# A change to a kernel

A Trainium2 kernel in raw Bass. Each change is traced through the code before it is run; then its result is given, and at the end why.

## The inputs

From the reference program:

~~~python
D_MODEL = 1024
BATCH = 1
SEQ = 256
DEPTH = 2
DEC_BATCH = 1
DEC_SEQ = 512
PAST_LEN = 128
N_MEM = 256
HY_WIDTH = 512
HY_CONV = 3
HY_EMB = 33
HY_BANDS = (HY_EMB - 1) // 2
HY_ORDER = 64
HY_DECAY_TARGET = 1e-2
HY_FAST_PCT = 0.3
HY_SLOW_PCT = 1.5
SSM_WIDTH = 512
SSM_HEAD_DIM = 64
SSM_HEADS = SSM_WIDTH // SSM_HEAD_DIM
SSM_GROUPS = 2
SSM_STATE = 128
SSM_CONV = 5
SSM_CHUNK = 128
BC_WIDTH = SSM_GROUPS * SSM_STATE
XBC_WIDTH = SSM_WIDTH + 2 * BC_WIDTH
MIX_WIDTH = HY_WIDTH + SSM_WIDTH
IN_WIDTH = 3 * HY_WIDTH + SSM_WIDTH + XBC_WIDTH + 2 * SSM_HEADS
XA_HEADS = 4
XA_HEAD_DIM = D_MODEL // XA_HEADS
D_FF = 4 * D_MODEL
EPS = 1e-5
kernel_name = "hyena_ssd_parallel_encoder"
f32 = jnp.float32
~~~

The reference program's inputs, by name, type and shape:

~~~text
x_prompt: float32 [1, 256, 1024]
x_sample: float32 [1, 512, 1024]
mem_prompt: float32 [1, 256, 1024]
mem_sample: float32 [1, 256, 1024]
norm_mix: float32 [2, 1024]
w_in: float32 [2, 1024, 3088]
hy_conv_w: float32 [2, 3, 1536]
hy_conv_b: float32 [2, 1536]
hy_fw1: float32 [2, 33, 64]
hy_fb1: float32 [2, 64]
hy_fw2: float32 [2, 64, 64]
hy_fb2: float32 [2, 64]
hy_fw3: float32 [2, 64, 1024]
hy_fb3: float32 [2, 1024]
hy_sin_freq: float32 [2, 64]
hy_bias: float32 [2, 512]
hy_norm: float32 [2, 512]
ssm_conv_w: float32 [2, 5, 1024]
ssm_conv_b: float32 [2, 1024]
ssm_dt_bias: float32 [2, 2, 8]
ssm_A_log: float32 [2, 2, 8]
ssm_D: float32 [2, 8]
ssm_norm: float32 [2, 512]
w_out: float32 [2, 1024, 1024]
norm_xattn: float32 [2, 1024]
norm_mem: float32 [2, 1024]
w_q: float32 [2, 1024, 1024]
w_kv: float32 [2, 1024, 2048]
w_o: float32 [2, 1024, 1024]
norm_mlp: float32 [2, 1024]
w_up: float32 [2, 1024, 4096]
w_down: float32 [2, 4096, 1024]
norm_final: float32 [1024]
~~~

## The kernel

This version passes the check below. Parts that the changes do not touch are left out, as marked.

~~~python
from contextlib import ExitStack
import numpy as np
import concourse.bass as bass
from concourse import mybir
F32 = mybir.dt.float32
F32R = mybir.dt.float32r
ALU = mybir.AluOpType
ACT = mybir.ActivationFunctionType
AX = mybir.AxisListType
P = 128
DEPTH = 2
D = 1024
KT = D // P
LP, LS = 256, 512
T = LP + LS
TT = T // P
# ... lines 17 to 25 left out
EPS = 1e-5
NEG = -1e30
SEQS = ((0, 2), (2, 6))
SEGS = ((0, LP), (LP, T))
C_IN, C_GATE, C_OUT, C_V0, C_K, C_V1, C_Q, C_O, C_MLP = 0, 20, 24, 32, 36, 44, 48, 56, 64
CH = C_MLP + 16 * QUARTERS
AHEAD = 2
T_IN, T_OUT, T_K, T_Q, T_O, T_MLP = 0, 20, 28, 36, 44, 52
TILES = T_MLP + 64
# ... lines 35 to 38 left out
for _name, _n in (("g_next", 8), ("g_xa", 8), ("g_mem", 8), ("g_mlp", 8), ("hcw", 36), ("hcb", 12),
                  ("scw", 40), ("scb", 8), ("hbias", 4), ("hnorm", 4), ("snorm", 4), ("fb1", 1),
                  ("fb2", 1), ("freq", 1), ("dtb", 16), ("alog", 16), ("D", 8), ("fw1", 64), ("fw2", 64),
                  ("wdt", 128)):
    PAR[_name] = _off
    _off += _n
NPAR = _off
CONST = {n: i * P for i, n in enumerate(("ident", "upper", "lower", "maskf", "maskb", "ones"))}
CONST["alt"] = 6 * P
CONST["g_first"] = CONST["alt"] + 1
# ... lines 49 to 55 stand in the diff
for _ in range(3):
    _m, _e = np.frexp(_rest)
    _part = float(np.ldexp(np.round(_m * 2 ** 9) / 2 ** 9, _e)) if len(PI_PARTS) < 2 else float(np.float32(_rest))
    PI_PARTS.append(_part)
    _rest -= _part
ROUND = 1.5 * 2 ** 23
# ... lines 62 to 64 left out
        self.eng, self.sem, self.base, self.n = eng, sem, 0, 0
# ... lines 66 to 69 left out
def build_trunk(nc, xT, memT, wstream, dft, fw3, params, consts, yT):
    ctx = ExitStack()
    with ctx:
        def sem(name):
            return ctx.enter_context(nc.semaphore(name))
        BASE = 16512
        TB = 4 * KT * T
# ... lines 77 to 90 left out
        X = place("X", [P, KT, T], oX)
        A_hi, A_lo = place("A_hi", [P, KT, T], oA, F32R), place("A_lo", [P, KT, T], oA + TB, F32R)
        B_hi, B_lo = place("B_hi", [P, KT, T], oB, F32R), place("B_lo", [P, KT, T], oB + TB, F32R)
        raw = place("raw", [P, AHEAD, D], oRAW)
        whi, wlo = place("whi", [P, 2, D], oHI, F32R), place("wlo", [P, 2, D], oLO, F32R)
        cst = small("cst", [P, NCONST])
        par = small("par", [P, NPAR])
        wdt2 = small("wdt2", [P, KT, 2, 16], F32R)
        rbc = small("rbc", [P, T])
        acc = small("acc", [P, T + 6])
# ... lines 101 to 103 left out
        rcol, rmem = small("rcol", [P, 8]), small("rmem", [P, 4])
# ... lines 105 to 157 left out
        mem_sq, mem_acc = rbc[:, 0:M2], rmem_bc[:, :]
# ... lines 159 to 161 left out
        itab = place("itab", [P, 3, D], oB + 24576)
# ... lines 163 to 169 left out
        xa, xb, xm = (A_hi, A_lo), (B_hi, B_lo), (m_hi, m_lo)
        G = [ctx.enter_context(nc.psum_tensor(f"G{i}", [P, 1024], F32)) for i in range(2)]
        M = [ctx.enter_context(nc.psum_tensor(f"M{i}", [P, 1024], F32)) for i in range(2)]
        PS, OUT_BANKS = (G[0], G[1], M[0]), (0, 1, 2, 1, 0, 1, 0, 1)
        MB = [M[0][:, 0:512], M[0][:, 512:1024], M[1][:, 0:512], M[1][:, 512:1024]]
        GB = [G[0][:, 0:512], G[0][:, 512:1024], G[1][:, 0:512], G[1][:, 512:1024]]
        def c_(name, a=0, b=P):
            o = CONST[name]
            return cst[:, o + a:o + b]
        def par_(name, i=0, n=1, rows=P):
# ... lines 180 to 188 stand in the diff
        fw3_in, out_done = sem("fw3_in"), sem("out_done")
# ... lines 190 to 195 stand in the diff
        sq_done, acc_step = sem("square_done"), sem("acc_step")
        xg_mix, xg_att, xg_mlp = sem("xg_mix"), sem("xg_att"), sem("xg_mlp")
        st_sum, st_var, st_std, st_rc, st_bc, st_rbc = (sem(n) for n in (
            "stat_sum", "stat_var", "stat_std", "stat_rcol", "stat_bc", "stat_rbc"))
        pre_sq = sem("pre_square")
# ... lines 201 to 229 left out
        NORMS = 5
# ... lines 231 to 246 left out
        B_BANKS = (MB[0], MB[1], MB[0])
        def ring_value(L, n):
            if n == N_FEAT:
                return L * 64 + 16
            return L * (64 if n % 2 == 0 else 48) + 16 * ((n - N_FWD) // 2 + (2 if n % 2 == 0 else 1))
# ... lines 252 to 264 stand in the diff
                        c = L * CH + i * AHEAD + (first + s)
                        sp.wait_ge(hi_done, c * 2 + 2)
                        sp.dma_start(raw[:, s, :], wstream[c + AHEAD]).then_inc(raw_in[s], 16)
            with sp.Fori(0, DEPTH) as L:
                sp.dma_start(ring[0:33, 0, 0:T], dft[N_FEAT][0:33, 0:T]).then_inc(ring_in[0], 16)
                chunks(L, 0, C_GATE + 2)
                sp.wait_ge(psum_free, L * TILES + 20 + 2)
                sp.dma_start(fw3_fwd, fw3[L][0:66, 0:HY]).then_inc(fw3_in, 16)
                sp.dma_start(fw3_bwd, fw3[L][0:66, HY:D]).then_inc(fw3_in, 16)
                sp.dma_start(acc[64:66, 0:T], dft[N_FEAT][64:66, 0:T]).then_inc(fw3_in, 16)
                for k in range(2):
                    c = L * CH + C_GATE + 2 + k
                    if k == 1:
                        sp.wait_ge(chunk_used, L * CH + (C_GATE + 2))
                        for n in range(3):
                            sp.dma_start(win[:, n, :], dft[N_WIN + n]).then_inc(win_in, 16)
                    sp.wait_ge(hi_done, c * 2 + 2)
                    sp.dma_start(raw[:, k, :], wstream[c + AHEAD]).then_inc(raw_in[k], 16)
                for n in range(N_FWD, N_INV):
                    u = n - 2
                    if n == N_FWD:
                        sp.wait_ge(off_add, L * 8 + 8)
                    elif u in (N_FWD, N_FWD + 1, N_FWD + 3):
                        sp.wait_ge(fk_mm, L * 12 + (2, 4, None, 8)[u - N_FWD])
                    elif u == N_FWD + 2:
                        sp.wait_ge(fw_mm, L * 6 + 2)
                    sp.dma_start(ring[:, n % 2, :], dft[n]).then_inc(ring_in[n % 2], 16)
                    if n == N_FWD + 3:
                        sp.wait_ge(ys_t, L * TT + TT)
                        for i in range(3):
                            sp.dma_start(itab[:, i, :], dft[N_INV + i]).then_inc(itab_in, 16)
                for k in range(KT):
                    c = L * CH + C_OUT + k
                    sp.wait_ge(hi_done, c * 2 + 2)
                    sp.dma_start(raw[:, k % AHEAD, :], wstream[c + AHEAD]).then_inc(raw_in[k % AHEAD], 16)
                    if k < 2:
                        sp.wait_ge(fw_mm, L * 6 + 6)
                    else:
                        sp.wait_ge(m_lod, L * KT + k - 1)
                    sp.dma_start(mraw[:, k % 2, :], memT[k * P:(k + 1) * P, :]).then_inc(mem_in[k % 2], 16)
                chunks(L, C_V0, CH - C_V0)
                sp.wait_ge(xg_mix, L * KT + 2 * KT)
                sp.dma_start(par[:, :], params[L + 1]).then_inc(s_par, 16)
            for k in range(KT):
                sp.wait_ge(out_r, k + 1)
                sp.dma_start(yT[k * P:(k + 1) * P, :], outs[:, k, :]).then_inc(out_done, 16)
# ... lines 311 to 355 stand in the diff
                act.wait_ge(s_par, L * 16 + 16)
                act.activation(wdt2[:, :, 0, :], par_("wdt", 0, 128).rearrange("p (k c) -> p k c", k=KT),
                               ACT.Copy).then_inc(wdt_h, 1)
                act.activation(negA[:, :], par_("alog", 0, 16), ACT.Exp).then_inc(wdt_h, 1)
                for j in range(20):
                    high_part(L, C_IN + j)
                    if j == 8:
                        act.wait_ge(cum_t, L + 1)
                        act.activation(cumT[:, :, :], MB[2][:, 128:384].rearrange("p (d l) -> p d l", d=2),
                                       ACT.Copy).then_inc(cum_hi, 1)
                    if j == 0:
                        std(L * NORMS + 1, TT, True)
                    if j in (6, 7):
                        for t in ((0, 1, 2, 3), (4, 5))[j - 6]:
                            act.wait_ge(x_t, L * 9 + (t + 1))
                            act.activation(xtok[:, t, :], MB[t % 4], ACT.Copy).then_inc(x_c, 1)
                    if j < 8:
                        dst = xsf[:, j, :] if j < 4 else bcf[:, j - 4, :]
                        act.wait_ge(conv_x, L * 8 + (j + 1))
                        act.activation(dst[:, 0:LP], tap[j % 2][:, 0:LP], ACT.Silu).then_inc(silu_d, 1)
                        act.activation(dst[:, LP:T], tap[j % 2][:, LP + 2:T + 2], ACT.Silu).then_inc(silu_d, 1)
                    if j == 2:
                        act.wait_ge(f_arg, L * 2 + 1)
                        act.activation(acc[0:64, 0:T], acc[0:64, 0:T], ACT.Sin).then_inc(f_sin, 1)
                    if j == 4:
# ... lines 381 to 383 left out
                        act.activation(acc[0:64, 0:T], acc[0:64, 0:T], ACT.Sin).then_inc(f_sin, 1)
# ... lines 385 to 389 left out
                    if j >= 8:
# ... lines 391 to 394 left out
                        act.activation(cbs[:, n % 2, :], MB[0][:, 0:P], ACT.Copy).then_inc(cb_c, 1)
                        t, g = n // 2, n % 2
                        for d in range(2):
                            for h in range(4):
                                ins = act.activation(expd[2 * (n % 2) + d][:, h, :], MB[2 + d][:, h * P:(h + 1) * P], ACT.Exp,
                                                     bias=ncum[:, d, t, 4 * g + h:4 * g + h + 1])
                            ins.then_inc(ssd_e, 1)
                def copy_b(i):
                    act.wait_ge(x_t, L * 9 + (7 + i))
                    act.activation(btok[:, 2 * i:2 * i + 2, :, :], B_BANKS[i].rearrange("p (t g n) -> p t g n", t=2, g=2),
                                   ACT.Copy).then_inc(x_c, 1)
                def first_state(s):
                    act.wait_ge(st_mm, L * 8 + (s + 1))
                    act.activation(hst[:, STEPS[s][0], :], S_BANK, ACT.Copy).then_inc(h_up, 1)
                def gates(t):
                    if t < TT - 1:
                        act.wait_ge(gate_mm, L * (TT - 1) + (t + 1))
                    else:
                        act.wait_ge(chunk_used, L * CH + (C_GATE + 4))
                    act.activation(gate[:, t, :], gate_bank(t), ACT.Silu, scale=rcol[:, t:t + 1]).then_inc(gate_ev, 1)
                def copy_z(t):
                    act.wait_ge(z_t, L * TT + t + 1)
                    act.activation(ztok[:, t, :], MB[t % 4], ACT.Copy).then_inc(z_c, 1)
                def copy_k(j, part):
                    act.wait_ge(fk_mm, L * 12 + (2 * j + part + 1))
                    act.activation(sp_(TILE_ORDER[j], part), K_BANKS[j % 2][part], ACT.Copy).then_inc(k_cp, 1)
                def scale_y(t):
                    act.activation(ysum[:, t, :], ysum[:, t, :], ACT.Copy, scale=stat[:, 2, t:t + 1]).then_inc(ys_n, 1)
                def copy_y(t):
                    act.wait_ge(ys_t, L * TT + t + 1)
                    act.activation(ysf[:, :, t * P:(t + 1) * P], Y_BANKS[t % 2].rearrange("p (j t) -> p j t", j=4),
                                   ACT.Copy).then_inc(ys_c, 1)
                def copy_odd(n, dst, banks):
                    half = dst.shape[2]
                    for j in range(4):
# ... lines 430 to 433 left out
                        act.activation(dst[:, j, :], banks[j][:, half:2 * half], ACT.Copy).then_inc(q_cp, 1)
# ... lines 435 to 459 left out
                act.activation(stat[:, 1, 0:TT], stat[:, 3, 0:TT], ACT.Sqrt).then_inc(ys_q, 1)
# ... lines 461 to 478 left out
                act.activation(acc[0:1, 0:HY], GB[2][0:1, :], ACT.Copy).then_inc(nyq, 1)
                act.activation(acc[32:33, 0:HY], GB[3][0:1, :], ACT.Copy).then_inc(nyq, 1)
                act.wait_ge(ys_c, L * TT + TT)
                for j in range(4):
                    act.activation(A_hi[:, j, :], ysf[:, j, :], ACT.Copy, scale=par_("snorm", j)).then_inc(ys_hi, 1)
                for j in range(2, 6):
                    for part in range(2):
                        copy_k(j, part)
                act.wait_ge(raw_in[0], L * (CH // AHEAD * 16) + 16 * ((C_OUT + 2) // AHEAD + 1))
# ... lines 488 to 494 stand in the diff
                for n, (a, b) in ((0, SEGS[0]), (4, SEGS[1])):
                    if n:
                        copy_odd(1, q_sample, INV_SAMPLE)
                    for j in range(4):
                        act.wait_ge(yh_r, L * 8 + (n + j + 1))
                        act.activation(yh_sq[j][:, a:b], yf[:, j, a:b], ACT.Square).then_inc(yh_s, 1)
                std(L * NORMS + 2)
                for j in range(4):
                    act.wait_ge(yh_n, L * 4 + j + 1)
                    act.activation(A_hi[:, 4 + j, :], yf[:, j, :], ACT.Copy).then_inc(yh_hi, 1)
                for m in range(KT):
                    if m:
                        high_part(L, C_OUT + m)
                    gained(m, (psum_free, L * TILES + (T_OUT + m + 3)), B_hi, par_("g_xa", m), L * 24 + m)
                    act.wait_ge(mem_in[m % 2], L * 64 + 16 * (m // 2 + 1))
                    act.activation(m_hi[:, m, :], mraw[:, m % 2, :], ACT.Copy, scale=par_("g_mem", m)).then_inc(m_hid, 1)
# ... lines 511 to 513 left out
                for m in range(16):
                    high_part(L, C_V0 + m)
                    if m in (3, 15):
                        h = m // 15
                        if h == 0:
                            std(L * NORMS + 3, 4)
                            act.wait_ge(st_rc, L * NORMS + 3)
                        for t in range(4):
                            act.activation(vt[:, t, h * 512:(h + 1) * 512], MB[t], ACT.Copy,
                                           scale=rmem[:, t:t + 1]).then_inc(v_ev, 1)
                def exps(h):
                    for i in range(3):
# ... lines 526 to 528 left out
                        for t in (2 * i, 2 * i + 1):
                            act.activation(prob[h % 2][:, t, :], sc_bank(t), ACT.Exp, bias=stat[:, 2, t:t + 1],
                                           scale=1.0 / 16.0, accum_out=stat[:, 3, t:t + 1]).then_inc(p_exp, 1)
# ... lines 532 to 538 left out
                for h in range(XH):
                    for i in range(3):
# ... lines 541 to 543 left out
                        act.activation(probT[h % 2][:, :, i * 256:(i + 1) * 256],
                                       tr_bank(i).rearrange("p (k t) -> p k t", k=2), ACT.Copy).then_inc(p_tc, 1)
                    if h + 1 < XH:
                        exps(h + 1)
                    for i in range(2):
                        act.wait_ge(o_mm, L * 8 + (2 * h + i + 1))
                        act.activation(B_hi[:, 2 * h + i, :], G[i][:, 256:1024], ACT.Copy).then_inc(o_hi, 1)
                for m in range(KT):
                    high_part(L, C_O + m)
                    gained(m, (psum_free, L * TILES + (T_O + m + 3)), A_hi, par_("g_mlp", m), L * 24 + (8 + m))
                def mlp_up(Lq, Lt, Lh, q0):
                    for m in range(8):
                        s = (m + 2) % AHEAD
                        act.wait_ge(raw_in[s], Lq * (16 // AHEAD) + 16 * ((m + 2) // AHEAD + 1))
                        split(s, Lq + m)
                        if q0 and m == 0:
                            std(L * NORMS + 5, TT, True)
                        act.wait_ge(psum_free, Lt + (m + 3))
                        act.activation(hidf[m % 2][:, :], relu[m % 2][:, :], ACT.Square).then_inc(h_sq, 1)
                        act.wait_ge(h_sq, Lh + (m + 1))
                        act.activation(B_hi[:, m, :], hidf[m % 2][:, :], ACT.Copy).then_inc(h_hi, 1)
# ... lines 565 to 573 stand in the diff
                with act.Fori(1, QUARTERS - 1) as q:
                    Lq = L * CH + q * 16 + C_MLP
                    mlp_up(Lq, L * TILES + q * 16 + T_MLP, L * 32 + q * 8, False)
# ... lines 577 to 583 stand in the diff
            if n:
                pe.wait_ge(cb_c, L * 12 + n)
                pe.wait_ge(ssd_e, L * 24 + 2 * n)
            else:
                pe.wait_ge(wide_r, L * 2 + 2)
                pe.wait_ge(tab_r, L * 3 + 3)
# ... lines 590 to 618 left out
        def _(pe):
            mm, turn = pe.matmul, pe.transpose
            def three(out, a_hi, a_lo, b_hi, b_lo, start, stop):
                mm(out, a_hi, b_hi, start=start, stop=False)
                mm(out, a_hi, b_lo, start=False, stop=False)
# ... lines 624 to 630 stand in the diff
                for k in range(*ks):
                    if k in (0, 4):
                        half_in(c, slot, k // 4)
                    if hook is not None and k in (hook_at or (4,)):
                        hook()
                    if ready is not None:
                        pe.wait_ge(ready[0], ready[1] + (k + 1))
                    w_hi, w_lo = (w[:, slot, k * P:(k + 1) * P] for w in (whi, wlo))
                    if aside:
                        w_hi, w_lo = (w[:, k * P:(k + 1) * P] for w in (wxh, wxl))
                    for w, parts in ((w_hi, src), (w_lo, src[:1])):
                        for a, b in cols:
                            out = PS[tp][:, 256 + a:256 + b] if len(cols) == 2 else PS[tp][:, 512:1024]
                            for p in parts:
                                last = mm(out, w, p[:, k, a:b], start=(k == 0 and w is w_hi and p is parts[0]),
                                          stop=(k == KT - 1 and w is w_lo))
                    if k == 3:
                        last.then_inc(half_used, 1)
                if ks[1] == KT:
                    last.then_inc(chunk_used, 1)
            def stat_sum(cols=TT, squares=acc, bank=MB[0]):
                for t in range(cols):
                    last = mm(bank[:, t:t + 1], squares[:, t * P:(t + 1) * P], c_("ones", 0, 1), start=True, stop=True)
                last.then_inc(st_sum, 1)
            def stat_bcast(value, r, cols=TT, dst=M[1][:, 256:1024]):
                pe.wait_ge(st_rc, value)
                for t in range(cols):
# ... lines 658 to 665 stand in the diff
                    if i == 1:
                        pe.wait_ge(s_par, L * 16 + 16)
                        pe.wait_ge(ring_in[0], ring_value(L, N_FEAT))
                        pe.wait_ge(st_rbc, L * 4 + 1)
                        wgt, src_ = par_("fw1", 0, P, 33), ring[0:33, 0, :]
                    else:
                        pe.wait_ge(f_sin, L * 2 + 1)
                        wgt, src_ = par_("fw2", 0, P, 64), acc[0:64, :]
                    for a, b in SEGS:
                        last = mm(M[1][:, 256 + a:256 + b], wgt, src_[:, a:b], start=True, stop=True)
                    last.then_inc(f_mm, 1)
                project(0, (xg_mix, L * KT))
# ... lines 678 to 688 stand in the diff
                pe.wait_ge(wdt_l, L + 1)
                for a, b in SEGS:
                    for k in range(KT):
                        both = wdt2[:, k, :, :].rearrange("p h c -> p (h c)")
                        mm(M[0][0:32, 256 + a:256 + b], both, A_hi[:, k, a:b], start=(k == 0), stop=False)
                        last = mm(M[0][0:32, 256 + a:256 + b], both, A_lo[:, k, a:b], start=False, stop=(k == KT - 1))
                last.then_inc(dt_p, 1)
                project(4)
                pe.wait_ge(dt_f, L + 1)
                hidden(2)
                for t in range(TT):
                    last = mm(MB[0][:, t * 16:(t + 1) * 16], dtf[0:32, t * P:(t + 1) * P], c_("stack", 0, 16)[0:32, :],
                              start=True, stop=True)
                last.then_inc(dt_t, 1)
                project(5)
# ... lines 704 to 707 left out
                project(6)
# ... lines 709 to 720 left out
                mm(MB[3][:, 0:96], c_("ones"), dA[:, :, :, :], start=True, stop=True).then_inc(cum_mm, 1)
# ... lines 722 to 772 left out
                pe.wait_ge(psum_free, L * TILES + 20 + 2)
                for i in range(4):
                    for h in range(2):
                        half_in(L * CH + (C_GATE + i), i % 2, h)
                    for t in range(TT):
                        for kk in range(2):
                            if t == TT - 1 and kk == 1:
                                last_g.then_inc(half_used, 1)
# ... lines 781 to 787 left out
                        if t == TT - 1:
                            last_g.then_inc(chunk_used, 1)
# ... lines 790 to 931 left out
                def values(h):
                    for i in range(4):
                        c = (C_V0, C_V1)[h] + i
                        for kk in range(2):
# ... lines 936 to 944 left out
                            if kk == 0:
                                last.then_inc(half_used, 1)
                        last.then_inc(chunk_used, 1)
# ... lines 948 to 950 left out
                pe.wait_ge(psum_free, L * TILES + T_K + 2)
# ... lines 952 to 957 left out
                for j in range(8):
# ... lines 959 to 965 left out
                    if j == 6:
                        pe.wait_ge(st_rbc, L * 4 + 3)
                        pe.wait_ge(psum_free, L * TILES + T_Q + 2 + 2)
                        scores(pe, L, 0)
                for h in range(XH):
                    if h == 0:
                        pe.wait_ge(psum_free, L * TILES + T_O + 2)
# ... lines 973 to 986 left out
                    for i in range(2):
# ... lines 988 to 990 left out
                        for sq_, (a, b) in enumerate(SEGS):
                            for kt in range(2):
                                last = mm(G[i][:, 256 + a:256 + b], vt[:, 2 * sq_ + kt, c0:c0 + P],
# ... lines 994 to 996 left out
                tile(L * CH + C_O, 0, L * TILES + T_O, 0, xb, (o_lo, L * 8))
                tile(L * CH + C_O + 1, 1, L * TILES + T_O + 1, 1, xb)
                with pe.Fori(1, KT // 2) as i:
                    for s in range(2):
                        tile(L * CH + i * 2 + (C_O + s), s, L * TILES + i * 2 + (T_O + s), s, xb)
                def up(c, t, first):
                    for m in range(8):
                        hook = (lambda: stat_bcast(L * NORMS + 5, rcol)) if first and m == 1 else None
                        tile(c + m, m % 2, t + m, m % 2, xa, (xg_mlp, L * KT) if first and m == 0 else None, hook)
                        if first and m == 0:
                            pe.wait_ge(acc_step, L * 24 + 17)
                            stat_sum()
                def down(c, t, h):
                    for m in range(8):
                        tile(c + (8 + m), m % 2, t + (8 + m), m % 2, xb, (h_lo, h) if m == 0 else None)
                up(L * CH + C_MLP, L * TILES + T_MLP, True)
                down(L * CH + C_MLP, L * TILES + T_MLP, L * 32)
                for q in range(1, QUARTERS):
# ... lines 1015 to 1022 stand in the diff
            link = ch.link
            tt, ts, stt = dve.tensor_tensor, dve.tensor_scalar, dve.scalar_tensor_tensor
            def f(ap):
                return ap.bitcast(F32)
            def variance(value, cols=TT, scale=1.0 / D, bank=MB[0]):
                dve.wait_ge(st_sum, value)
                ts(stat[:, 0, 0:cols], bank[:, 0:cols], scale, EPS, ALU.mult, ALU.add).then_inc(st_var, 1)
            def one_over(value, r, cols=TT):
                dve.wait_ge(st_std, value)
                dve.reciprocal(r[:, 0:cols], stat[:, 1, 0:cols]).then_inc(st_rc, 1)
                dve.wait_ge(st_rc, value)
            def spread(value, dst, src=M[1][:, 256:1024]):
                dve.tensor_copy(dst[:, 0:src.shape[1]], src).then_inc(st_rbc, 1)
                dve.wait_ge(st_rbc, value)
            def statistics(value, spreads):
                variance(value)
                one_over(value, rcol)
                dve.wait_ge(st_bc, value)
                spread(spreads, rbc)
            def add_square(n, m):
                dve.wait_ge(sq_done, n + 1)
                if m == 0:
                    dve.tensor_copy(acc[:, 0:T], sq[:, 0:T]).then_inc(acc_step, 1)
# ... lines 1046 to 1070 stand in the diff
                if m < KT - 1:
                    link(ins)
# ... lines 1073 to 1078 stand in the diff
                dve.wait_ge(wdt_h, L * 2 + 2)
                tt(wdt2[:, :, 1, :], par_("wdt", 0, 128).rearrange("p (k c) -> p k c", k=KT), f(wdt2[:, :, 0, :]),
                   ALU.subtract).then_inc(wdt_l, 1)
                for i in range(2):
                    link(dve.memset(pad[i][:, 0:2], 0.0))
                    link(dve.memset(pad[i][:, 2 + LP:4 + LP], 0.0))
                    link(dve.memset(pad[i][:, 4 + T:6 + T], 0.0))
                def conv(j, i, taps, w, bias, dst, unpadded=None):
                    dve.wait_ge(chunk_used, L * CH + (j + 1))
                    p = pad[i]
                    link(tt(p[:, 2:2 + LP], G[j % 2][:, 256:512], rbc[:, 0:LP], ALU.mult))
                    tt(p[:, 4 + LP:4 + T], G[j % 2][:, 512:1024], rbc[:, LP:T], ALU.mult).then_inc(psum_free, 1)
                    dve.wait_ge(psum_free, L * TILES + (j + 3))
                    n, first = T + 2, 2 - taps // 2
                    link(ts(dst[:, 0:n], p[:, first:first + n], w(0), bias, ALU.mult, ALU.add))
                    for k in range(1, taps):
                        if unpadded is not None and k == taps - 1:
                            for (a, b), gap in ((SEGS[0], 0), (SEGS[1], 2)):
                                link(stt(out=unpadded[:, a:b], in0=p[:, first + k + a + gap:first + k + b + gap], scalar=w(k),
                                         in1=dst[:, a + gap:b + gap], op0=ALU.mult, op1=ALU.add))
                            continue
                        ins = stt(out=dst[:, 0:n], in0=p[:, first + k:first + k + n], scalar=w(k), in1=dst[:, 0:n],
# ... lines 1101 to 1115 left out
                def project(j):
                    if j < 8:
                        if j >= 2:
                            dve.wait_ge(silu_d, L * 16 + 2 * (j - 1))
                        conv(j, j % 2, 5, lambda k: par_("scw", 5 * j + k), par_("scb", j), tap[j % 2])
                        return
                    if j in (8, 9):
                        dve.wait_ge(silu_d, L * 16 + 2 * (j - 1))
                    n = j - 8
                    i = (4 + n // 2 if n % 2 == 0 else 8 + n // 2) if n < 8 else n - 8
                    conv(j, j % 2, 3, lambda k: par_("hcw", 3 * i + k), par_("hcb", i), tap[j % 2],
                         x0f[:, n - 8, :] if n >= 8 else None)
                    if n < 8 and n % 2:
                        z = zf[:, n // 2, :]
                        link(tt(z[:, 0:LP], tap[0][:, 0:LP], tap[1][:, 0:LP], ALU.mult))
                        tt(z[:, LP:T], tap[0][:, LP + 2:T + 2], tap[1][:, LP + 2:T + 2], ALU.mult).then_inc(z_rdy, 1)
                        dve.wait_ge(z_rdy, L * 4 + (n // 2 + 1))
# ... lines 1133 to 1138 left out
                tt(dtf[0:32, :], M[0][0:32, 256:1024], rbc[0:32, :], ALU.mult).then_inc(dt_f, 1)
# ... lines 1140 to 1173 left out
                dve.tensor_copy(mask_r[:, :, :].rearrange("p d l -> p (d l)"), c_("maskf", 0, 2 * P)).then_inc(tab_r, 1)
                dve.tensor_copy(group_r[:, :], c_("group", 0, 12)).then_inc(tab_r, 1)
# ... lines 1176 to 1190 left out
                for d in range(2):
                    tt(wide[:, d, :, :], f(cumT[:, d:d + 1, :]).to_broadcast([P, 4, P]),
                       c_("head", 0, 4).rearrange("p (h l) -> p h l", l=1).to_broadcast([P, 4, P]), ALU.mult).then_inc(wide_r, 1)
# ... lines 1194 to 1257 left out
                tt(fw3_dif, fw3_fwd, fw3_bwd, ALU.subtract).then_inc(fw3_r, 1)
# ... lines 1259 to 1283 left out
                tt(rbc[:, 0:HY], hp(0, 0), hp(1, 0), ALU.add).then_inc(alt_r, 1)
                dve.wait_ge(yg_s, L * TT + TT)
                ts(stat[:, 3, 0:TT], stat[:, 2, 0:TT], 1.0 / SSM, EPS, ALU.mult, ALU.add).then_inc(ys_v, 1)
                dve.wait_ge(ys_q, L + 1)
                dve.reciprocal(stat[:, 2, 0:TT], stat[:, 1, 0:TT]).then_inc(ys_r, 1)
# ... lines 1289 to 1307 left out
                for j in range(4):
                    dve.wait_ge(ys_hi, L * 4 + (j + 1))
                    stt(out=A_lo[:, j, :], in0=ysf[:, j, :], scalar=par_("snorm", j), in1=f(A_hi[:, j, :]),
                        op0=ALU.mult, op1=ALU.subtract).then_inc(y_rdy, 1)
# ... lines 1312 to 1338 left out
                dve.wait_ge(st_bc, L * NORMS + 2)
# ... lines 1340 to 1343 left out
                for j in range(4):
# ... lines 1345 to 1347 left out
                    tt(A_lo[:, 4 + j, :], yf[:, j, :], f(A_hi[:, 4 + j, :]), ALU.subtract).then_inc(y_rdy, 1)
                for m in range(KT):
# ... lines 1350 to 1358 left out
                    stt(out=m_lo[:, m, :], in0=mraw[:, m % 2, :], scalar=par_("g_mem", m), in1=f(m_hi[:, m, :]),
                        op0=ALU.mult, op1=ALU.subtract).then_inc(m_lod, 1)
                variance(L * NORMS + 3, 4, 1.0 / D, GB[0])
                one_over(L * NORMS + 3, rmem, 4)
                dve.wait_ge(st_bc, L * NORMS + 3)
                spread(L * 4 + 2, rmem_bc, GB[0])
                for j in range(8):
                    dve.wait_ge(chunk_used, L * CH + (C_K + j + 1))
                    tt(kf[:, j, :], G[j % 2][:, 512:1024], rmem_bc[:, :], ALU.mult).then_inc(psum_free, 1)
# ... lines 1368 to 1385 left out
                statistics(L * NORMS + 4, L * 4 + 3)
                for j in range(8):
                    if j == 7:
                        softmax(0)
                    dve.wait_ge(chunk_used, L * CH + (C_Q + j + 1))
                    tt(q_at(j), G[j % 2][:, 256:1024], rbc[:, :], ALU.mult).then_inc(psum_free, 1)
                for h in range(XH):
                    if h + 1 < XH:
                        softmax(h + 1)
                    for i in range(2):
                        dve.wait_ge(o_hi, L * 8 + (2 * h + i + 1))
                        tt(B_lo[:, 2 * h + i, :], G[i][:, 256:1024], f(B_hi[:, 2 * h + i, :]), ALU.subtract).then_inc(o_lo, 1)
                for m in range(KT):
                    residual(L * CH + (C_O + m), L * TILES + (T_O + m), m % 2, m, xa, par_("g_mlp", m), xg_mlp,
                             L * 24 + (16 + m), L * 24 + (8 + m))
                def mlp_up(c, t, h):
                    for m in range(8):
                        dve.wait_ge(chunk_used, c + (m + 1))
                        stt(out=relu[m % 2][:, :], in0=G[m % 2][:, 256:1024], scalar=0.0, in1=rbc[:, :],
                            op0=ALU.max, op1=ALU.mult).then_inc(psum_free, 1)
                        dve.wait_ge(h_hi, h + (m + 1))
                        tt(B_lo[:, m, :], hidf[m % 2][:, :], f(B_hi[:, m, :]), ALU.subtract).then_inc(h_lo, 1)
                def mlp_down(c, t, last=False):
# ... lines 1409 to 1415 stand in the diff
                mlp_up(L * CH + C_MLP, L * TILES + T_MLP, L * 32)
                mlp_down(L * CH + C_MLP, L * TILES + T_MLP)
                with dve.Fori(1, QUARTERS - 1) as q:
                    mlp_up(L * CH + q * 16 + C_MLP, L * TILES + q * 16 + T_MLP, L * 32 + q * 8)
                    mlp_down(L * CH + q * 16 + C_MLP, L * TILES + q * 16 + T_MLP)
# ... lines 1421 to 1427 stand in the diff
                    op0=ALU.mult, op1=ALU.mult).then_inc(out_r, 1)
def tiles_of(w):
    k, m = w.shape
    return w.reshape(k // P, P, m // P, P).transpose(2, 1, 0, 3).reshape(m // P, P, k)
def rows_of(w):
    return w.reshape(4, 2, P, 512).transpose(0, 2, 1, 3).reshape(4, P, D)
def weight_stream(i):
    out = []
    for n in range(DEPTH):
# ... lines 1437 to 1442 left out
        out += list(rows_of(w_kv[:, D:D + 512])) + list(tiles_of(w_kv[:, 0:D])) + list(rows_of(w_kv[:, D + 512:]))
        out += list(tiles_of(i["w_q"][n])) + list(tiles_of(i["w_o"][n]))
        for q in range(QUARTERS):
            out += list(tiles_of(up[:, q * D:(q + 1) * D])) + list(tiles_of(down[q * D:(q + 1) * D, :]))
    out += out[:AHEAD]
    return np.ascontiguousarray(np.stack(out))
def parameters(i):
    out = np.zeros((DEPTH + 1, P, NPAR), np.float32)
# ... lines 1451 to 1454 left out
    for n in range(DEPTH):
# ... lines 1456 to 1471 left out
        put(n, "D", np.broadcast_to(i["ssm_D"][n][None, :], (P, 8)))
# ... lines 1473 to 1475 left out
    put(DEPTH, "g_next", cols(i["norm_final"]))
    return out
def constants(i):
    out = np.zeros((P, NCONST), np.float32)
    s, l = np.arange(P)[:, None], np.arange(P)[None, :]
# ... lines 1481 to 1486 stand in the diff
    used = row < 48
    out[used, CONST["group"] + row[used] // 4] = 1
    out[used, CONST["head"] + row[used] % 4] = 1
    out[np.arange(32), CONST["stack"] + np.arange(32) % 16] = 1
    return out
# ... lines 1492 to 1494 left out
def shifted(k, t, length):
    angle = np.pi / (2 * length) * ((k[:, None] * (2 * t[None, :] + 1)) % (4 * length))
    out = np.stack([np.cos(angle), -np.sin(angle)])
    out[1, k == 0] = -(-1.0) ** t
    return out
def dft_stream():
    chunks = np.zeros((DFT, P, D), np.float32)
# ... lines 1502 to 1587 left out
~~~

## The check

Each version is built for the chip and then run in the instruction-level simulator with its race detector on. The run must end, and the outputs must be finite and agree with the reference within bounds. A version can fail by a data race, a semaphore race, a deadlock, NaN or inf, wrong values, a read of memory that it has not written, or a refusal by the build. The simulator fills memory that was never written with NaN and refuses most reads of bytes that still belong to an earlier tile. The race detector takes semaphore waits and drains, with what follows from them, as order. Queue order serves between TensorE's matmuls and transposes, except in the row-tile case below; on another engine it does not order a compute instruction's write after an earlier compute instruction's read, whatever the distance. It also counts as data races, when nothing orders them, two engines on one PSUM bank and 32-partition quadrant, reads included; two matmuls from different row tiles of one tiling mode into one bank and quadrant; and two Pool instructions in which different Q7 cores both read or both write the same 16 partitions, the cores being counted from each operand's start partition. A wait on an engine's compute instruction covers its earlier compute instructions. Most reads of SBUF or PSUM bytes last written under another tensor's name are refused, padding included.

## Change 1, to the kernel above

~~~diff
--- before.py
+++ after.py
@@ -49,7 +49,8 @@
 CONST["group"] = CONST["g_first"] + 8
 CONST["head"] = CONST["group"] + 12
 CONST["stack"] = CONST["head"] + 4
-NCONST = CONST["stack"] + 16
+CONST["eps"] = CONST["stack"] + 16
+NCONST = CONST["eps"] + 1
 TWO_PI = 2 * np.pi
 PI_PARTS = []
 _rest = TWO_PI
@@ -180,9 +181,9 @@
             o = PAR[name] + i
             return par[0:rows, o:o + n]
         ident = c_("ident")
-        s_cst, s_par = sem("const_in"), sem("params_in")
+        s_gain, s_cst, s_par = sem("first_gain_in"), sem("const_in"), sem("params_in")
         mem_q, mem_s = sem("mem_square"), sem("mem_squares_added")
-        x_in = [sem(f"x_in{i}") for i in range(4)]
+        x_in = [sem(f"x_in{i}") for i in range(KT)]
         raw_in = [sem(f"raw_in{i}") for i in range(AHEAD)]
         ring_in = [sem(f"ring_in{i}") for i in range(2)]
         mem_in = [sem(f"mem_in{i}") for i in range(2)]
@@ -190,6 +191,7 @@
         hi_done, neg_done, chunk_used = sem("hi_done"), sem("neg_done"), sem("chunk_used")
         half_used = sem("half_used")
         lo_in = [[sem(f"lo_in{s}_{h}") for h in range(2)] for s in range(2)]
+        lo_first = sem("first_low_parts")
         psum_free = sem("psum_free")
         v_step = sem("vector_step")
         g_hi = sem("xg_hi")
@@ -252,13 +254,16 @@
         block = ctx.enter_context(nc.Block())
         @block.sync
         def _(sp):
-            sp.dma_start(cst[:, :], consts).then_inc(s_cst, 16)
-            for i in range(4):
-                if i < AHEAD:
-                    sp.dma_start(raw[:, i, :], wstream[i]).then_inc(raw_in[i], 16)
-                sp.dma_start(X[:, 2 * i:2 * i + 2, :],
-                             xT[2 * i * P:(2 * i + 2) * P, :].rearrange("(k p) t -> p k t", p=P)).then_inc(x_in[i], 16)
+            g0 = CONST["g_first"]
+            sp.dma_start(raw[:, 0, :], wstream[0]).then_inc(raw_in[0], 16)
+            sp.dma_start(cst[:, g0:g0 + KT], consts[:, g0:g0 + KT]).then_inc(s_gain, 16)
+            for k in range(KT):
+                sp.dma_start(X[:, k, :], xT[k * P:(k + 1) * P, :]).then_inc(x_in[k], 16)
+            sp.dma_start(raw[:, 1, :], wstream[1]).then_inc(raw_in[1], 16)
+            sp.dma_start(cst[:, 0:g0], consts[:, 0:g0]).then_inc(s_cst, 16)
+            sp.dma_start(cst[:, g0 + KT:], consts[:, g0 + KT:]).then_inc(s_cst, 16)
             sp.dma_start(par[:, :], params[0]).then_inc(s_par, 16)
+            sp.wait_ge(lo_first, 4)
             def chunks(L, first, number):
                 with sp.Fori(0, number // AHEAD) as i:
                     for s in range(AHEAD):
@@ -311,45 +316,49 @@
             sp.wait_ge(out_done, KT * 16)
         @block.gpsimd
         def _(pool):
-            for c in range(DEPTH * CH):
+            for c in range(AHEAD, DEPTH * CH):
                 for h in range(2):
                     part = slice(h * 512, (h + 1) * 512)
-                    pool.wait_ge(neg_done, 2 * c + h + 1)
+                    pool.wait_ge(neg_done, 2 * (c - AHEAD) + h + 1)
                     low = wxl[:, part] if c % CH == C_OUT + 2 else wlo[:, c % 2, part]
                     pool.dma_start(low, wstream[c][:, part],
                                    accum_op=ALU.add).then_inc(lo_in[c % 2][h], 16)
         @block.scalar
         def _(act):
-            def split(s, c=None):
+            def split(s, c):
                 for h in range(2):
                     part = slice(h * 512, (h + 1) * 512)
-                    if c is not None:
-                        act.wait_ge((half_used, chunk_used)[h], c + 1)
+                    act.wait_ge((half_used, chunk_used)[h], c + 1)
                     act.activation(wlo[:, s, part], raw[:, s, part], ACT.Copy, scale=-1.0).then_inc(neg_done, 1)
                     act.activation(whi[:, s, part], raw[:, s, part], ACT.Copy).then_inc(hi_done, 1)
             def high_part(L, c):
                 s = (c + 2) % AHEAD
                 act.wait_ge(raw_in[s], L * (CH // AHEAD * 16) + 16 * ((c + 2) // AHEAD + 1))
                 split(s, L * CH + c)
-            def gained(m, ready, dst_hi, gain, sq_n):
+            def gained(m, ready, dst_hi, gain, sq_n, square_first=False):
                 act.wait_ge(*ready)
-                act.activation(dst_hi[:, m, :], X[:, m, :], ACT.Copy, scale=gain).then_inc(g_hi, 1)
+                if not square_first:
+                    act.activation(dst_hi[:, m, :], X[:, m, :], ACT.Copy, scale=gain).then_inc(g_hi, 1)
                 act.wait_ge(acc_step, sq_n + 1)
                 act.activation(sq[:, 0:T], X[:, m, :], ACT.Square).then_inc(sq_done, 1)
+                if square_first:
+                    act.activation(dst_hi[:, m, :], X[:, m, :], ACT.Copy, scale=gain).then_inc(g_hi, 1)
             def std(value, cols=TT, load=False):
                 if load:
                     act.preload_act_table(ACT.Sqrt)
                 act.wait_ge(st_var, value)
                 act.activation(stat[:, 1, 0:cols], stat[:, 0, 0:cols], ACT.Sqrt).then_inc(st_std, 1)
+            def first_chunk(s):
+                act.wait_ge(raw_in[s], 16)
+                for h in range(2):
+                    part = slice(h * 512, (h + 1) * 512)
+                    act.activation(whi[:, s, part], raw[:, s, part], ACT.Copy).then_inc(hi_done, 1)
+            first_chunk(0)
+            act.wait_ge(s_gain, 16)
             for m in range(KT):
-                if m in (0, 2):
-                    act.wait_ge(raw_in[m // 2], 16)
-                    split(m // 2)
-                if m == 0:
-                    act.wait_ge(s_cst, 16)
-                if m % 2 == 0:
-                    act.wait_ge(x_in[m // 2], 16)
+                act.wait_ge(x_in[m], 16)
                 act.activation(A_hi[:, m, :], X[:, m, :], ACT.Copy, scale=c_("g_first", m, m + 1)).then_inc(g_hi, 1)
+            first_chunk(1)
             for m in range(KT):
                 act.activation(x_sq[:, m, :], X[:, m, :], ACT.Square).then_inc(pre_sq, 1)
             with act.Fori(0, DEPTH) as L:
@@ -488,7 +497,7 @@
                 act.wait_ge(fw_mm, L * 6 + 6)
                 for h in range(2):
                     part = slice(h * 512, (h + 1) * 512)
-                    act.wait_ge(lo_in[0][h], L * (CH * 8) + (C_OUT * 8 + 16))
+                    act.wait_ge(lo_in[0][h], L * (CH * 8) + C_OUT * 8)
                     act.activation(wxl[:, part], raw[:, 0, part], ACT.Copy, scale=-1.0).then_inc(neg_done, 1)
                     act.activation(wxh[:, part], raw[:, 0, part], ACT.Copy).then_inc(hi_done, 1)
                 copy_odd(0, q_prompt, INV_PROMPT)
@@ -565,9 +574,11 @@
                 def mlp_down(Lq, last):
                     for m in range(8):
                         s = (m + 10) % AHEAD
+                        if last and m == 7:
+                            gained(m, (psum_free, L * TILES + (T_MLP + 56 + m + 3)), A_hi, par_("g_next", m), L * 24 + (16 + m), True)
                         act.wait_ge(raw_in[s], Lq * (16 // AHEAD) + 16 * ((m + 10) // AHEAD + 1))
                         split(s, Lq + (m + 8))
-                        if last:
+                        if last and m < 7:
                             gained(m, (psum_free, L * TILES + (T_MLP + 56 + m + 3)), A_hi, par_("g_next", m), L * 24 + (16 + m))
                 mlp_up(L * CH + C_MLP, L * TILES + T_MLP, L * 32, True)
                 mlp_down(L * CH + C_MLP, False)
@@ -577,7 +588,8 @@
                     mlp_down(Lq, False)
                 mlp_up(L * CH + (C_MLP + 48), L * TILES + (T_MLP + 48), L * 32 + 24, False)
                 mlp_down(L * CH + (C_MLP + 48), True)
-            std(DEPTH * NORMS + 1)
+            act.wait_ge(st_sum, DEPTH * NORMS + 1)
+            act.activation(rbc[:, :], M[1][:, 256:1024], ACT.Sqrt, scale=1.0 / D, bias=c_("eps", 0, 1)).then_inc(st_std, 1)
         def blocks(pe, L, n):
             t, g = n // 2, n % 2
             tk = slice(t * P, (t + 1) * P)
@@ -624,7 +636,10 @@
                 return mm(out, a_lo, b_hi, start=False, stop=stop)
             def half_in(c, s, h):
                 pe.wait_ge(hi_done, c * 2 + (h + 1))
-                pe.wait_ge(lo_in[s][h], c * 8 + (16 - 8 * s))
+                if isinstance(c, int) and c < AHEAD:
+                    pe.wait_ge(lo_first, 2 * s + h + 1)
+                else:
+                    pe.wait_ge(lo_in[s][h], c * 8 - 8 * s)
             def tile(c, slot, t, tp, src, ready=None, hook=None, cols=SEGS, ks=(0, KT), hook_at=None, aside=False):
                 if ks[0] == 0:
                     pe.wait_ge(psum_free, t + 1)
@@ -658,8 +673,7 @@
                     last = mm(dst[:, t * P:(t + 1) * P], r[:, t:t + 1].to_broadcast([P, P]), ident,
                               start=True, stop=True)
                 last.then_inc(st_bc, 1)
-            pe.wait_ge(s_cst, 16)
-            with pe.Fori(0, DEPTH) as L:
+            for L in range(DEPTH):
                 def project(j, ready=None, hook=None, hook_at=None):
                     tile(L * CH + j, j % 2, L * TILES + j, j % 2, xa, ready, hook, hook_at=hook_at)
                 def hidden(i):
@@ -678,11 +692,12 @@
                 steps = iter((0, 1))
                 def mixer_stat():
                     if next(steps) == 0:
+                        pe.wait_ge(s_cst, 32)
                         pe.wait_ge(acc_step, L * 24 + 1)
                         stat_sum()
                     else:
                         stat_bcast(L * NORMS + 1, rcol)
-                project(1, None, mixer_stat, (4, 6))
+                project(1, None, mixer_stat, (5, 6))
                 project(2)
                 hidden(1)
                 project(3)
@@ -1015,8 +1030,9 @@
                     up(L * CH + (q * 16 + C_MLP), L * TILES + (q * 16 + T_MLP), False)
                     down(L * CH + (q * 16 + C_MLP), L * TILES + (q * 16 + T_MLP), L * 32 + q * 8)
             pe.wait_ge(acc_step, DEPTH * 24 + 1)
-            stat_sum()
-            stat_bcast(DEPTH * NORMS + 1, rcol)
+            for a, b in SEGS:
+                last = mm(M[1][:, 256 + a:256 + b], c_("ones"), acc[:, a:b], start=True, stop=True)
+            last.then_inc(st_sum, 1)
         @block.vector
         def _(dve):
             ch = Chain(dve, v_step)
@@ -1046,25 +1062,34 @@
                 else:
                     tt(acc[:, 0:T], acc[:, 0:T], sq[:, 0:T], ALU.add).then_inc(acc_step, 1)
                 dve.wait_ge(acc_step, n + 2)
-            def residual(c, t, tp, m, dst=None, gain=None, ready=None, n_hi=None, n_sq=None):
+            def residual(c, t, tp, m, dst=None, gain=None, ready=None, n_hi=None, n_sq=None, square_first=False):
                 dve.wait_ge(chunk_used, c + 1)
                 dve.wait_ge(psum_free, t + 2)
                 tt(X[:, m, :], X[:, m, :], PS[tp][:, 256:1024], ALU.add).then_inc(psum_free, 1)
                 if dst is None:
                     return
                 dve.wait_ge(psum_free, t + 3)
+                if square_first:
+                    add_square(n_sq, m)
                 dve.wait_ge(g_hi, n_hi + 1)
                 stt(out=dst[1][:, m, :], in0=X[:, m, :], scalar=gain, in1=f(dst[0][:, m, :]),
                     op0=ALU.mult, op1=ALU.subtract).then_inc(ready, 1)
-                add_square(n_sq, m)
+                if not square_first:
+                    add_square(n_sq, m)
             dve.memset(stat[:, 0, :], 0.0).then_inc(psum_free, 1)
             dve.memset(stat[:, 1, :], 0.0).then_inc(psum_free, 1)
             dve.wait_ge(psum_free, 2)
-            dve.wait_ge(s_cst, 16)
+            def first_low(s):
+                for h in range(2):
+                    part = slice(h * 512, (h + 1) * 512)
+                    dve.wait_ge(hi_done, 2 * s + h + 1)
+                    tt(wlo[:, s, part], raw[:, s, part], f(whi[:, s, part]), ALU.subtract).then_inc(lo_first, 1)
+            first_low(0)
             for m in range(KT):
                 dve.wait_ge(g_hi, m + 1)
                 stt(out=A_lo[:, m, :], in0=X[:, m, :], scalar=c_("g_first", m, m + 1), in1=f(A_hi[:, m, :]),
                     op0=ALU.mult, op1=ALU.subtract).then_inc(xg_mix, 1)
+            first_low(1)
             for m in range(1, KT):
                 dve.wait_ge(pre_sq, m + 1)
                 ins = tt(acc[:, 0:T], x_sq[:, 0, :] if m == 1 else acc[:, 0:T], x_sq[:, m, :], ALU.add)
@@ -1073,6 +1098,7 @@
                 else:
                     ins.then_inc(acc_step, 1)
                     dve.wait_ge(acc_step, 1)
+            dve.wait_ge(s_cst, 32)
             start = ch.n
             with dve.Fori(0, DEPTH) as L:
                 ch.base = L * V_LAYER
@@ -1409,7 +1435,7 @@
                     for m in range(8):
                         if last:
                             residual(c + (8 + m), t + (8 + m), m % 2, m, xa, par_("g_next", m), xg_mix,
-                                     L * 24 + (24 + m), L * 24 + (16 + m))
+                                     L * 24 + (24 + m), L * 24 + (16 + m), m == 7)
                         else:
                             residual(c + (8 + m), t + (8 + m), m % 2, m)
                 statistics(L * NORMS + 5, L * 4 + 4)
@@ -1421,7 +1447,9 @@
                 mlp_up(L * CH + (C_MLP + 48), L * TILES + (T_MLP + 48), L * 32 + 24)
                 mlp_down(L * CH + (C_MLP + 48), L * TILES + (T_MLP + 48), True)
             assert ch.n - start == V_LAYER, ("V_LAYER", ch.n - start)
-            statistics(DEPTH * NORMS + 1, DEPTH * 4 + 1)
+            dve.wait_ge(st_std, DEPTH * NORMS + 1)
+            dve.reciprocal(rbc[:, :], rbc[:, :]).then_inc(st_rc, 1)
+            dve.wait_ge(st_rc, DEPTH * NORMS + 1)
             dve.wait_ge(s_par, DEPTH * 16 + 16)
             for k in range(KT):
                 stt(out=outs[:, k, :], in0=X[:, k, :], scalar=par_("g_next", k), in1=rbc[:, :],
@@ -1481,6 +1509,7 @@
     for name, a in (("ident", s == l), ("upper", s <= l), ("lower", s >= l), ("maskf", np.where(s <= l, 0, NEG)),
                     ("maskb", np.where(s >= l, 0, NEG)), ("ones", np.ones((P, P)))):
         out[:, CONST[name]:CONST[name] + P] = a
+    out[:, CONST["eps"]] = EPS
     out[:, CONST["alt"]] = (-1.0) ** np.arange(P)
     out[:, CONST["g_first"]:CONST["g_first"] + KT] = i["norm_mix"][0].reshape(KT, P).T
     row = np.arange(P) % 64
~~~

### Trace

1. Hunks in order.
- Constants: `CONST["eps"]` at column 809; NCONST 809 → 810.
- Semaphores: adds `s_gain`, `lo_first`; `x_in` 4 → 8.
- SP prologue: `cst` arrives in three DMAs (gains on `s_gain`, two on `s_cst`), X in eight, then `wait_ge(lo_first, 4)`.
- Pool: starts at chunk 2, `neg_done` index shifted by 2.
- Act: `split` always waits; `gained` gets `square_first`; `first_chunk` writes only `whi`.
- C_OUT wait on `lo_in[0]` lowered by 16.
- Act `mlp_down`: m=7 of the last quarter runs `gained` before `split`.
- Act end: Sqrt of M[1] into `rbc`.
- PE: `half_in` splits on chunk number; the L loop is unrolled; `s_cst` wait moves into `mixer_stat`, hook (4,6) → (5,6); a final ones-matmul fills M[1][:,256:1024].
- DVE: `first_low`; `square_first` in `residual`; `s_cst` wait after the prologue; final reciprocal on `rbc`.
- Host: `eps` column filled.

2. Column layout: 6*128=768, alt 768, g_first 769..776, group 777..788, head 789..792, stack 793..808, eps 809. The DMAs cover 0:769, 769:777 and 777:810, disjoint and complete. Growth is four bytes per partition. `out[:, CONST["eps"]] = EPS` fills the new column.

3. Does any engine read `cst` before its DMA? Act reads g_first after `act.wait_ge(s_gain, 16)`. DVE reads g_first after `dve.wait_ge(g_hi, m + 1)`, whose increment follows that Act wait. PE's project(0) reads only whi, wlo, A_hi and A_lo; project(1) has a hook at k=5 that waits `s_cst` 32 before `c_("ones", 0, 1)`. `hidden` reads par, under s_par. DVE waits `s_cst` 32 before the L loop. Two DMAs of 16 share `s_cst`, but 32 is met only when both have finished, in keeping with the Trainium skill's DMA page, where only the full count means that all data landed.

4. Are X reads covered? Act's A_hi pass waits `x_in[m]` 16 for each m, and DVE follows through g_hi. The pre_sq pass comes after all eight waits. Each semaphore has one DMA.

5. First chunks. SP loads raw[0], raw[1]. Act `first_chunk(0)` gives hi_done 1, 2; `first_chunk(1)` gives 3, 4. DVE waits `2 * s + h + 1` = 1,2 and 3,4, then writes `wlo = raw - f(whi)`, giving lo_first 1..4 in that same order. PE for c=0 waits lo_first 1, 2; for c=1, 3, 4. Every half has its writer before its reader. The operands are SBUF, all from partition 0, with an F32R output like the existing A_lo writes.

6. Could raw be overwritten while DVE still reads it? Before, hi_done covered Act's reads only, and now DVE reads as well. SP passes `sp.wait_ge(lo_first, 4)` before any chunk load, so raw[0] receives chunk 2 only after all four subtractions.

7. Could whi/wlo be overwritten early? Act's `split(0, 0)` for chunk 2 waits half_used 1 and chunk_used 1. PE increments those after matmuls that followed its lo_first waits, so DVE's reads of whi and writes of wlo precede. Slot 1 has the same chain with counts 2.

8. Pool counts. neg_done no longer counts chunks 0 and 1. Chunk 2 half 0 waits 1, half 1 waits 2; chunk 127 half 1 waits 2*125+2=252, the 252nd of the increments that Act makes in chunk order. Chunk 26 goes to wxl; its negation is the special block, the 49th and 50th increments, and Pool waits 2*24+1=49 and 50. These agree.

9. lo_in counts. Slot 0, chunk 2: one DMA, 16; PE waits 2*8-0=16. Chunk 3: 24-8=16. Chunk 127: 1016-8=1008=16*63, and odd chunks 3..127 number 63. Layer 1, chunk 128: 1024=16*64, even chunks 2..128 number 64. The Act C_OUT wait is 192 for L=0: chunk 24, twelve DMAs, 192. Uses of lo_in in lines 790 to 931 are not printed.

10. Does the prologue deadlock? Act: chunk 0, eight gains, chunk 1, squares, loop. DVE: low 0, eight xg_mix, low 1, squares, s_cst. Every DMA these wait for (raw, gains, X, raw[1], cst, par) is issued before SP's wait. Act's later raw_in 32 in `high_part` needs SP past lo_first 4, which DVE reaches without anything from the L loop. PE project(0) needs psum_free 1, given by the memsets. No cycle.

11. PE unroll. `isinstance(c, int) and c < AHEAD` is true only for c=0, 1 of layer 0; layer 1 starts at 128. In the W_O tiles `with pe.Fori(1, KT // 2)` makes c an expression, which takes the else branch with c*8-8*s, right for those chunks. With L=0 the sum becomes a plain integer plus an expression; the printed lines contradict nothing there. `mixer_stat` is rebuilt each layer.

12. Hook at k=5 then 6: stat_sum writes MB[0], the tile accumulates in G[1]. Act's `std` sits after `high_part(L, C_IN)`, which needs chunk_used of chunk 0, already given by project(0). DVE variance and reciprocal then free PE at k=6.

13. `square_first`, m=7. Act waits psum_free from the residual add, then acc_step L*24+24. After m=6 (n=L*24+22) acc_step stands at n+2=L*24+24. Act squares, sq_done, then writes A_hi, g_hi; DVE adds, acc_step L*24+25, then writes A_lo and increments xg_mix. Both sides have the same order. Does moving `gained` before `split(s, Lq + 15)` starve PE? Tile 7 uses chunk Lq+15, split at m=5; the delayed split is for the next layer's chunk 1. Nothing that gained(7) needs depends on it.

14. Does the par reload race with the moved gain read? SP waits xg_mix L*KT+16, whose last increment follows g_hi of m=7, hence Act's read. Ordered.

15. Final norm. PE waits acc_step 49, DVE's last add. M[1]'s last reader, `spread` in statistics 5, is earlier on DVE, so covered. Outputs are columns 256..511 (bank 0) and 512..1023 (bank 1), each within one bank. Ones of [128,128] leave the column sum on every partition. st_sum was 10, becomes 11, which Act awaits.

16. Act computes sqrt(sum/D + eps) into rbc, shape [P,768] matching M[1][:,256:1024]. Was rbc still read? Its last DVE reader, relu of the last quarter, precedes acc_step 49. Is `eps` visible to Act? st_sum comes from PE, which had waited s_cst 32. Bias is a [P,1] pointer operand, which the Trainium skill's ScalarE page allows.

17. DVE waits st_std 11 (5 per layer plus 1), inverts rbc in place at matching addresses, waits st_rc 11, then uses rbc. The dropped st_var, st_bc and st_rbc increments have no printed waiter left.

18. Weighing: no step leaves an unordered access or an unmet count. The riskiest new access is DVE's read of raw in `first_low`, closed by `sp.wait_ge(lo_first, 4)`. The residual doubt is in unprinted lines and in mixing a plain integer L with the inner loop's expression. The forecast is a pass.

Verdict before the run: it passes the check (chance of passing: 85 in 100).

### Result

The version passed the check. It also gave the right result on a Trainium2 chip.

## Why change 1 passed

A near version failed with a data race:

~~~text
RaceCondition: Single-core race (core 0)
WRITE(raw_54) without proper synchronization with prior op READ(raw_54) which is DVE instruction #3, but this WRITE is only synchronized with DVE instructions through #0. The current op is SDMA packets on HWDGE queue of SP (qSPDynamicHW) engines 0,1,2,3,4,5,6,7,8,9,10,11,12,13,14,15 (#15 on engine 0).
Prior Instruction I-12602 : DVE TensorTensor out=[dt.float32r@wlo_56_set:[[2048, 128], [1, 512]]] in=[dt.float32@raw_54_set:[[2048, 128], [1, 512]], dt.float32@whi_55_set:[[2048, 128], [1, 512]]] op=AluOpType.subtract  update:S[lo_in0_0]+=16
[cut]
~~~

From that version to this one (the hunks that bear on the fault; 3 others are left out):

~~~diff
--- before.py
+++ after.py
@@ -192,4 +192,5 @@
         half_used = sem("half_used")
         lo_in = [[sem(f"lo_in{s}_{h}") for h in range(2)] for s in range(2)]
+        lo_first = sem("first_low_parts")
         psum_free = sem("psum_free")
         v_step = sem("vector_step")
@@ -263,4 +264,5 @@
             sp.dma_start(cst[:, g0 + KT:], consts[:, g0 + KT:]).then_inc(s_cst, 16)
             sp.dma_start(par[:, :], params[0]).then_inc(s_par, 16)
+            sp.wait_ge(lo_first, 4)
             def chunks(L, first, number):
                 with sp.Fori(0, number // AHEAD) as i:
@@ -1079,5 +1084,5 @@
                     part = slice(h * 512, (h + 1) * 512)
                     dve.wait_ge(hi_done, 2 * s + h + 1)
-                    tt(wlo[:, s, part], raw[:, s, part], f(whi[:, s, part]), ALU.subtract).then_inc(lo_in[s][h], 16)
+                    tt(wlo[:, s, part], raw[:, s, part], f(whi[:, s, part]), ALU.subtract).then_inc(lo_first, 1)
             first_low(0)
             for m in range(KT):
~~~

The place most likely to break is the reuse of `raw`. In the starting kernel only Act read `raw` for the first chunks: Pool added `wstream[c][:, part]` from DRAM into `wlo`. Act's `hi_done` increments therefore told SP that the slot was free, through `sp.wait_ge(hi_done, c * 2 + 2)`. Now DVE reads `raw` too, in `tt(wlo[:, s, part], raw[:, s, part], f(whi[:, s, part]), ALU.subtract)`. It starts only after the same `hi_done`, so that semaphore says nothing about when its read ends.

The near version had this subtract but no SP wait on it. Its message names DVE instruction I-12602, which reads `raw_54_set` and updates `S[lo_in0_0]+=16`: the first half of `first_low(0)`. The writer is an SP DMA on qSPDynamicHW, likely the load of chunk 2 into `raw[:, 0, :]`, ordered with DVE only "through #0".

Here each subtract ends in `.then_inc(lo_first, 1)`, and SP passes `sp.wait_ge(lo_first, 4)` before `chunks` issues any load. The four increments come only from the four subtractions, so all reads of both slots are finished. The deciding rule is the checker's, shown by the message: a DMA write must be ordered after an earlier read on another engine. The DMA page agrees that semaphore waits belong to the issuing sequencer.

The trace in hindsight. The forecast was right. Step 6 decided it: it asked whether `raw` could be overwritten while DVE still reads it, and closed this with `sp.wait_ge(lo_first, 4)`, the line that the near version lacked. Recounted: `lo_first` reaches 4 from two slots of two halves; chunk 127 half 1 waits for `neg_done` 252; odd chunks 3 to 127 number 63, giving 1008; `acc_step` ends at 1 + 48 = 49. Step 9 left the `lo_in` uses in left-out lines open, and step 11 left open an integer `L` mixed with loop expressions; the pass settles both for the build and the simulator, and the correct chip result supports them.

To carry over. When work on a staging buffer moves to another engine, check that whoever refills the buffer waits for that engine's reads, since the old "buffer free" semaphore counts only the old reader.
